# A change to a kernel

A Trainium2 kernel in raw Bass. Each change is traced through the code before it is run; then its result is given, and at the end why.

## The inputs

From the reference program:

~~~python
D_MODEL = 2048
BATCH = 1
SEQ = 512
DEPTH = 1
DEC_BATCH = 1
DEC_SEQ = 64
PAST_LEN = 128
CHUNK = 64
N_META = 16
HEAD_DIM = 64
MIX_WIDTH = D_MODEL
FOX_WIDTH = MIX_WIDTH // 2
SWA_WIDTH = MIX_WIDTH - FOX_WIDTH
N_FOX_HEADS = FOX_WIDTH // HEAD_DIM
N_SWA_HEADS = SWA_WIDTH // HEAD_DIM
N_SWA_KV = N_SWA_HEADS // 4
SWA_GROUP = N_SWA_HEADS // N_SWA_KV
SWA_KV_WIDTH = N_SWA_KV * HEAD_DIM
WINDOW = 128
WINDOW_CHUNKS = WINDOW // CHUNK
N_BUCKETS = 32
MAX_DISTANCE = 128
Q_BLOCK = 128
ALPHA = (2 * DEPTH) ** 0.25
BETA = (8 * DEPTH) ** -0.25
LN_EPS = 1e-5
NEG = -1e30
SCALE = HEAD_DIM ** -0.5
SPLIT_SIZES = (FOX_WIDTH, FOX_WIDTH, FOX_WIDTH, FOX_WIDTH, N_FOX_HEADS,
               SWA_WIDTH, SWA_KV_WIDTH, SWA_KV_WIDTH, SWA_WIDTH)
IN_COLS = sum(SPLIT_SIZES)
kernel_name = "hybrid_fox_swa_streaming_step"
_drawn_inputs = setup_inputs
def setup_inputs(seed: int = 0) -> dict:
    key = jax.random.key(seed)
    ks = jax.random.split(key, 16)
    swa_len = min(WINDOW, PAST_LEN)
    f32 = jnp.float32
    return {
        "x_prompt": jax.random.normal(ks[0], (BATCH, SEQ, D_MODEL), f32),
        "x_sample": jax.random.normal(ks[1], (DEC_BATCH, DEC_SEQ, D_MODEL), f32),
        "cache_fox_k": jax.random.normal(ks[2], (DEPTH, DEC_BATCH, PAST_LEN, N_FOX_HEADS, HEAD_DIM), f32),
        "cache_fox_v": jax.random.normal(ks[3], (DEPTH, DEC_BATCH, PAST_LEN, N_FOX_HEADS, HEAD_DIM), f32),
        "cache_fox_logf": jax.nn.log_sigmoid(2.0 + jax.random.normal(ks[4], (DEPTH, DEC_BATCH, PAST_LEN, N_FOX_HEADS), f32)),
        "cache_swa_k": jax.random.normal(ks[5], (DEPTH, DEC_BATCH, swa_len, N_SWA_KV, HEAD_DIM), f32),
        "cache_swa_v": jax.random.normal(ks[6], (DEPTH, DEC_BATCH, swa_len, N_SWA_KV, HEAD_DIM), f32),
        "meta_tokens": jax.random.normal(ks[7], (N_META, D_MODEL), f32),
        "w_in": jax.random.normal(ks[8], (DEPTH, D_MODEL, IN_COLS), f32) * D_MODEL ** -0.5,
        "b_forget": 2.0 + 0.5 * jax.random.normal(ks[9], (DEPTH, N_FOX_HEADS), f32),
        "swa_sinks": 0.5 * jax.random.normal(ks[10], (DEPTH, N_SWA_HEADS), f32),
        "rel_bias": 0.1 * jax.random.normal(ks[11], (N_BUCKETS, N_SWA_HEADS), f32),
        "w_out": jax.random.normal(ks[12], (DEPTH, MIX_WIDTH, D_MODEL), f32) * (MIX_WIDTH ** -0.5 * BETA),
        "ln_g": 1.0 + 0.05 * jax.random.normal(ks[13], (DEPTH, D_MODEL), f32),
        "ln_b": 0.02 * jax.random.normal(ks[14], (DEPTH, D_MODEL), f32),
    }
def setup_inputs(seed=0):
    import zlib
    import numpy as np
    out = dict(_drawn_inputs(seed))
    spreads = {}
    factors = {'cache_fox_k': 4.382,
     'cache_fox_v': 3.027,
     'cache_fox_logf': 8.0,
     'swa_sinks': 52.661,
     'rel_bias': 24.237,
     'ln_b': 2.793}
    for name, (base, spread) in spreads.items():
        noise = np.random.default_rng([zlib.crc32(name.encode()), seed]).standard_normal(out[name].shape)
        drawn = base * np.exp(spread * noise) if base else spread * noise
        out[name] = __import__('jax').numpy.asarray(drawn.astype(out[name].dtype))
    for name, factor in factors.items():
        out[name] = (out[name] * factor).astype(out[name].dtype)
    return out
~~~

## The kernel

This version passes the check below. Parts that the changes do not touch are left out, as marked.

~~~python
from contextlib import ExitStack
import numpy as np
import concourse.bass as bass
from concourse import mybir
F32 = mybir.dt.float32
F32R = mybir.dt.float32r
ALU = mybir.AluOpType
ACT = mybir.ActivationFunctionType
AX = mybir.AxisListType.X
P = 128
D_MODEL = 2048
SEQ, DEC_SEQ, PAST, N_META = 512, 64, 128, 16
HD, CHUNK = 64, 64
N_HEADS = 16
WINDOW = 128
N_BUCKETS, MAX_DISTANCE = 32, 128
SCALE = HD ** -0.5
# ... lines 18 to 20 left out
KO = D_MODEL // P
TOK = N_META + SEQ + DEC_SEQ
NQ = SEQ + DEC_SEQ
NEW = N_META + SEQ
C_LEN = NEW + PAST + DEC_SEQ
C_SAMPLE = NEW
KEYS = NEW + DEC_SEQ + PAST
FOX_PAIRS = SWA_PAIRS = N_HEADS // 2
# ... lines 29 to 39 left out
SLOTS = 4
# ... lines 41 to 47 left out
UNITS = [(index, head) for index in range(5) for head in range(2)]
QTILE = [3, 2, 1, 0, 4]
# ... lines 50 to 63 left out
class Fox:
    PIECES = 12
    @staticmethod
    def base(g):
        return 12 * g
    @staticmethod
    def first(u):
        return 2 * u if u < 2 else u + 2
    @staticmethod
    def keys(tile):
        return N_META + P * (tile + 1) if tile < 4 else PAST + DEC_SEQ
# ... lines 75 to 78 left out
    def blocks(tile):
# ... lines 80 to 90 left out
class Swa:
    PIECES = 10
    @staticmethod
    def base(g):
        return 10 * g + 2 * FOX_PAIRS
    @staticmethod
    def first(u):
        return u
    @staticmethod
    def keys(tile):
        return {0: N_META + P, 4: PAST + DEC_SEQ}.get(tile, 2 * P)
# ... lines 102 to 105 left out
    def blocks(tile):
# ... lines 107 to 112 left out
    def bias_parts(tile):
        if tile == 4:
            return [(0, DEC_SEQ, PAST), (DEC_SEQ, PAST, 0)]
        return [(0, Swa.keys(tile), 2 * P - Swa.keys(tile))]
    @staticmethod
    def value_blocks():
        return ([(0, N_META)] + [(N_META + P * j, P) for j in range(3)], [(N_META + 3 * P, P), (NEW, DEC_SEQ)])
    @staticmethod
    def value_copies():
        return (N_META, 0, 1, 0, 0), (P, 1, 3, 0, 1), (P, 4, 1, 1, 0), (DEC_SEQ, V_NEW, 1, 1, 1)
class Stretch:
    def __init__(self, tiles, n0, own=None, pair=None, kv=None, kind=None, g=None, kvs=None,
                 turn_before=None, keep=False, first=False, final=False):
        self.tiles, self.n0, self.own, self.pair, self.kv = tiles, n0, own, pair, kv
        self.kind, self.g, self.kvs = kind, g, kvs
        self.turn_before, self.keep, self.first, self.final = turn_before, keep, first, final
# ... lines 129 to 135 stand in the diff
        else:
            score = [u + 1 for u in range(10)]
            turn, value = [[min(u + c, self.steps - 1) for u in range(10)] for c in (4, 7)]
        self.score_at, self.turn_at, self.value_at = score, turn, value
        self.out_at = None if kind is None or keep else value[-1] + 2
        self.before_at = 0 if final else 2
        self.v_at = None
        if "v" in tiles:
            self.v_at = value[-1] + 3 if kind else 20
        self.begin = 2 * STEPS if first else 0
        self.end = max(self.steps, (self.out_at or 0) + 1)
    def at(self, plan, s):
        return [u for u in range(10) if self.kind and plan[u] == s]
    def bank(self, k, h):
        return 2 + h if self.first and k == 1 else h
    def score_bank(self, p):
# ... lines 152 to 161 stand in the diff
    with ctx:
        place = [(nc.sbuf_base + 63) // 64 * 64]
        def sb(name, shape, dt, at=None):
            size = int(np.prod(shape[1:])) * 4
            if at is None:
                at = place[0]
                place[0] += (size + 31) // 32 * 32
            return nc.alloc_sbuf_tensor_at(name, shape, dt, offset=at)
        def sem(name):
            return ctx.enter_context(nc.semaphore(name))
        xh_at = place[0]
        xh = sb("xh", [P, KO, TOK], F32R)
        xl = sb("xl", [P, KO, TOK], F32R)
        mix_parts = sb("mix_parts", [P, KO, 2 * NQ], F32R, at=xh_at)
        LOW = SEQ + 2 * DEC_SEQ
        w_raw_at = place[0]
        w_raw = [sb(f"w_raw{i}", [P, W_LEN], F32) for i in range(2)]
        wh = [sb(f"wh{i}", [P, W_LEN], F32R) for i in range(2)]
# ... lines 180 to 216 stand in the diff
        gate_terms = sb("gate_terms", [N_HEADS, 5, TOK], F32, at=gates_at)
        z, e, u1, wk, az = (gate_terms[:, i, :] for i in range(5))
        cT = sb("cT", [N_HEADS, C_LEN], F32, at=gates_at + 5 * TOK * 4)
        ones = cbc[0:16, 0, 0:TOK]
        lfT = kT[0:16, :]
        more_at, norm_at = attention_at, attention_at + 4 * 4 * W_LEN
        wh += [sb(f"wh{2 + i}", [P, W_LEN], F32R, at=more_at + 2 * i * 4 * W_LEN) for i in range(2)]
        wl += [sb(f"wl{2 + i}", [P, W_LEN], F32R, at=more_at + (2 * i + 1) * 4 * W_LEN) for i in range(2)]
        stats = sb("stats", [P, MT, NT, 6], F32, at=norm_at)
        moments = sb("moments", [P, MT, 2], F32, at=norm_at + 512)
        rstd = sb("rstd", [P, 2, MT], F32, at=norm_at + 576)
        eps = sb("eps", [P, 1], F32, at=norm_at + 640)
        sample_high = sb("sample_high", [P, 512], F32, at=norm_at + 704)
        gain = sb("gain", [P, D_MODEL], F32, at=w_raw_at)
        shift = sb("shift", [P, D_MODEL], F32, at=w_raw_at + 4 * W_LEN)
        ps = ctx.enter_context(nc.psum_tensor("ps", [P, 8, 512], F32))
# ... lines 233 to 235 left out
        rel_copies = nc.dram_tensor("rel_copies", [N_HEADS, P, REL], F32, kind="Internal").ap()
        x_loaded = [sem(f"x_loaded{i}") for i in range(X_PARTS)]
        wff_loaded, small_loaded = sem("wff_loaded"), sem("small_loaded")
        wff_high, wff_low = sem("wff_high"), sem("wff_low")
        w_half_loaded = [sem(f"w_half_loaded{i}") for i in range(4)]
        w_loaded = [sem("w_loaded0"), sem("w_loaded1")]
        x_high, x_low = sem("x_high"), sem("x_low")
        w_high, w_low = sem("w_high"), sem("w_low")
        projected = [sem("projected0"), sem("projected1")]
        evacuated = [sem("evacuated0"), sem("evacuated1")]
        gates_joined = sem("gates_joined")
        gates_summed, gate_step, gate_exp = sem("gates_summed"), sem("gate_step"), sem("gate_exp")
        c_ready, c_stored, cq_turned, cq_ready = (sem(n) for n in ("c_ready", "c_stored", "cq_turned", "cq_ready"))
        lf_stored = sem("lf_stored")
        bias_made, bias_stored, bias_copied = sem("bias_made"), sem("bias_stored"), sem("bias_copied")
        constants, ones_made = sem("constants"), sem("ones_made")
        zeros, bias_masked = sem("zeros"), sem("bias_masked")
        row_terms_loaded = sem("row_terms_loaded")
        k_cached, v_cached = sem("k_cached"), sem("v_cached")
        q_high, k_split = sem("q_high"), sem("k_split")
        kc_high, kc_split = sem("kc_high"), sem("kc_split")
        k_stored, v_stored, kept_stored = sem("k_stored"), sem("v_stored"), sem("kept_stored")
# ... lines 258 to 268 stand in the diff
        out_tile_done = sem("out_tile_done")
        out_summed, residual, stat_done = sem("out_summed"), sem("residual"), sem("stat_done")
        moments_ready, root_ready, rstd_ready, eps_ready, centred, normed = (
            sem(n) for n in ("moments_ready", "root_ready", "rstd_ready", "eps_ready", "centred", "normed"))
        sample_joined, sample_added = sem("sample_joined"), sem("sample_added")
        y_stored = sem("y_stored")
        pool_passed = sem("pool_passed")
        def whole(engine, run):
            run(Stretch("vgqk", 0, own=Fox, pair=0, kv=0, first=True))
            with engine.Fori(1, FOX_PAIRS) as g:
                run(Stretch("vgqk", 4 * g, own=Fox, pair=g, kv=g, kind=Fox, g=g - 1, kvs=g))
            for m in range(2):
                first, n0 = FOX_PAIRS + 4 * m, 4 * FOX_PAIRS + 10 * m
                run(Stretch("vgqk", n0, own=Swa, pair=first, kv=FOX_PAIRS + m, kind=Swa if m else Fox,
                            g=first - 1, kvs=FOX_PAIRS + m, turn_before=first - 2 if m else None, keep=True))
                with engine.Fori(first + 1, first + 4) as g:
                    run(Stretch("gq", 2 * g + (n0 + 2 - 2 * first), own=Swa, pair=g, kind=Swa, g=g - 1,
                                kvs=FOX_PAIRS + m + 1, turn_before=g - 2, keep=True))
# ... lines 287 to 297 left out
        def head_rows(head):
            return slice(HD * head, HD * head + HD)
# ... lines 300 to 318 left out
        def _(sp):
            sp.dma_start(wff, w_ff).then_inc(wff_loaded, 16)
            for what, i in opening:
                if what == "x":
                    sp.dma_start(x_raw[:, x_part(i), :], xT[:, x_part(i), :]).then_inc(x_loaded[i], 16)
                else:
                    slot, a = w_part(i)
                    sp.dma_start(w_raw[slot][:, a], w_all[slot, :, a]).then_inc(w_half_loaded[i], 16)
                if what == "x" and i == 1:
                    for dst, src in ((bf[:], b_f), (lfc, lf_cache), (relT, rel),
                                     (sink[:], sinks.partition_broadcast(P))):
                        sp.dma_start(dst, src).then_inc(small_loaded, 16)
            def load_weights(n, slot, halves):
                sp.wait_ge(w_high, halves)
                sp.wait_ge(w_low, halves)
                sp.dma_start(w_raw[slot][:], w_all[bass.ds(n, 1)].rearrange("a p n -> p (a n)")
                             ).then_inc(w_loaded[slot], 16)
# ... lines 336 to 340 left out
            for i, (dst, src) in enumerate(((gain, ln_g), (shift, ln_b))):
                sp.wait_ge(w_high, 2 * (W_TILES - 1 + i))
                sp.wait_ge(w_low, 2 * (W_TILES - 1 + i))
                sp.dma_start(dst[:], src.partition_broadcast(P)).then_inc(norm_loaded, 16)
# ... lines 345 to 352 left out
        def _(pool):
            pool.dma_start(kept_k, keep_k).then_inc(kept_stored, 16)
            pool.dma_start(kept_v, keep_v).then_inc(kept_stored, 16)
            nc.gpsimd.memset(ident[:], 0.0).then_inc(constants, 1)
# ... lines 357 to 362 left out
            nc.gpsimd.memset(q2[:, 2 * NQ:].bitcast(F32), 0.0).then_inc(zeros, 1)
            nc.gpsimd.memset(pt_meta[:], 0.0).then_inc(zeros, 1)
            nc.gpsimd.memset(v_nat[:, 4:6, :], 0.0).then_inc(zeros, 1)
            nc.gpsimd.memset(cq[:], 0.0).then_inc(zeros, 1)
            pool.wait_ge(constants, 4)
            pool.wait_ge(zeros, 4)
            nc.gpsimd.memset(k_low[HD:P, 0, :].bitcast(F32), 0.0).then_inc(zeros, 1)
            pool.wait_ge(zeros, 5)
            nc.gpsimd.memset(k_low[0:HD, 1, :].bitcast(F32), 0.0).then_inc(zeros, 1)
            pool.wait_ge(zeros, 6)
# ... lines 373 to 379 left out
            def load_bias(g):
                for i, (a, b, lo, hi) in enumerate(((0, CHUNK, 0, 3 * CHUNK), (CHUNK, P, CHUNK, 2 * P))):
                    base = rel_copies[bass.ds(2 * g - 2 * FOX_PAIRS, 2), a, P - 1 - a + lo:P - a + lo]
                    src = bass.AP(tensor=base.tensor, offset=base.offset,
                                  ap=[[REL - 1, b - a], [P * REL, 2], [1, hi - lo]])
                    pool.dma_start(bias[a:b, :, lo:hi], src).then_inc(row_terms_loaded, 16)
            def run(st):
                g, kv = st.pair, st.kv
                before = st.kind is not None
                if st.own is Swa and st.kind is Fox:
                    pool.dma_start(rel_copies, rel_rows.rearrange("h (o n) -> h o n", o=1)
                                   .broadcast_to([N_HEADS, P, REL])).then_inc(bias_copied, 16)
                    pool.wait_ge(bias_copied, 16)
                if kv is not None:
                    for h in range(2):
                        pool.wait_ge(evacuated[h], st.n0 + 1)
                    row = (kv if st.own is Fox else kv - FOX_PAIRS) * P
                    out = fvT if st.own is Fox else svT
                    pool.sem_inc(pool_passed, 1)
                    pool.dma_start(out[bass.ds(row, P), :], vT[:]).then_inc(v_stored, 16)
                if st.own is Fox:
                    pool.wait_ge(c_stored, 16)
                    if before:
                        pool.wait_ge(score_read, Fox.base(g))
                    pool.sem_inc(pool_passed, 1)
                    for head in range(2):
                        pool.dma_start(cbc[:, head, :], c_rows[bass.ds(2 * g + head, 1), :]
                                       .rearrange("a n -> (a n)").partition_broadcast(P)
                                       ).then_inc(row_terms_loaded, 16)
                if st.own is Swa:
                    pool.wait_ge(score_read, Swa.base(g))
                    pool.sem_inc(pool_passed, 1)
                    if st.kind is Fox:
# ... lines 413 to 417 left out
                if kv is not None:
                    if before:
                        pool.wait_ge(scored, st.kind.base(st.g) + st.kind.PIECES)
                    pool.sem_inc(pool_passed, 1)
# ... lines 422 to 428 stand in the diff
                    for h in range(2):
                        pool.wait_ge(evacuated[h], st.n0 + len(st.tiles))
                    out = fkT if st.own is Fox else skT
# ... lines 432 to 438 stand in the diff
                    pool.wait_ge(mix_low, over if m == 0 else KO)
                src = x_p[m * P:(m + 1) * P, :] if m < 4 else x_s
                pool.dma_start(rows[row_range(m), m, :], src).then_inc(rows_loaded, 16)
            for s, n in ((v_stored, KV_SETS), (k_stored, KV_SETS), (kept_stored, 2), (lf_stored, 1)):
                pool.wait_ge(s, 16 * n)
        @block.scalar
        def _(act):
            def weights_high(n, slot, half, free=None):
                raw = slot % 2
                if half == 0:
                    act.wait_ge(w_loaded[raw], 8 * (n - raw))
                    if free is not None:
                        act.wait_ge(*free)
                a = half * (W_LEN // 2)
                nc.scalar.activation(wh[slot][:, a:a + W_LEN // 2], w_raw[raw][:, a:a + W_LEN // 2],
                                     ACT.Copy).then_inc(w_high, 1)
            def evacuate(st, k, h):
                tile, n = st.tiles[k], st.n0 + k
                act.wait_ge(projected[h], n + 1)
                first, width = span(tile, h)
                src = ps[:, st.bank(k, h), 0:width]
                if tile == "g":
                    if h == 1:
                        act.wait_ge(evacuated[0], n + 1)
                    nc.scalar.activation(g_tmp[:], src, ACT.Tanh, scale=0.5).then_inc(silu_tanh, 1)
                elif tile == "q":
                    for head in range(2):
                        r = head_rows(head)
                        at = head * NQ + first - N_META
                        ins = nc.scalar.activation(q2[r, at:at + width], ps[r, st.bank(k, h), 0:width], ACT.Copy,
                                                   scale=SCALE)
                    ins.then_inc(q_high, 1)
                else:
# ... lines 472 to 481 left out
                    nc.scalar.activation(dst[:, first:first + width], src, ACT.Copy).then_inc(evacuated[h], 1)
            def cached_high(st):
                act.wait_ge(k_cached, 16 * st.kv + 16)
                for head in range(2):
                    for to in (head_rows(0), head_rows(1)):
                        ins = nc.scalar.activation(k2[to, head, TOK:], kc[head_rows(head), :], ACT.Copy)
                ins.then_inc(kc_high, 1)
            def probabilities(st, u):
                index, head = UNITS[u]
                tile, slot, n = QTILE[index], u % 5, 10 * st.g + u + 1
                act.wait_ge(max_ready, n)
                t = tb[:, u % SLOTS, 0:st.kind.keys(tile)]
                nc.scalar.activation(t, t, ACT.Exp, bias=neg_max[:, slot:slot + 1],
                                     accum_out=total[:, slot:slot + 1]).then_inc(exp_done, 1)
                if st.kind is Swa:
                    nc.scalar.activation(sink_exp[:, slot:slot + 1], sink_pair[:, head:head + 1], ACT.Exp,
# ... lines 498 to 505 stand in the diff
                    bank = st.turn_bank(p)
# ... lines 507 to 527 stand in the diff
                    if what == "x":
                        act.wait_ge(x_loaded[i], 16)
                        nc.scalar.activation(xh[:, x_part(i), :], x_raw[:, x_part(i), :], ACT.Copy
                                             ).then_inc(x_high, 1)
                    else:
                        slot, a = w_part(i)
# ... lines 534 to 539 stand in the diff
                weights_high(2, 0, 1)
                evacuate(st, 1, 0)
            def gates():
                act.wait_ge(gates_summed, 1)
                for h in range(2):
                    half = slice(h * (TOK // 2), (h + 1) * (TOK // 2))
                    ins = nc.scalar.activation(e[:, half], ps[32:48, O_BANK + h, 0:TOK // 2], ACT.Copy)
                ins.then_inc(gates_joined, 1)
                act.wait_ge(gate_step, 2)
                nc.scalar.activation(e, az, ACT.Exp, scale=-1.0).then_inc(gate_exp, 1)
                act.wait_ge(gate_step, 3)
                nc.scalar.activation(az, u1, ACT.Ln).then_inc(gate_exp, 1)
            def mixed_high(ko):
                act.wait_ge(gated, 2 * ko + 2)
                nc.scalar.activation(mix_parts[:, ko, 0:NQ], mixT[:, ko, 0:NQ], ACT.Copy).then_inc(mix_high, 1)
            def run(st):
                if st.final:
# ... lines 557 to 559 left out
                for s in range(st.begin, st.end + 1):
# ... lines 561 to 566 left out
                        n = st.n0 + k
                        weights_high(n + 1, (k + 1) % 2, r // 4,
                                     (projected[1], n))
                    for u in st.at(st.score_at, s - 1):
# ... lines 571 to 578 stand in the diff
                        out_split(weights_high, s)
                        for ko in mixed_at(s):
                            mixed_high(ko)
            whole(act, run)
            def join_sample(summed, bank):
                act.wait_ge(out_summed, summed)
                nc.scalar.activation(sample_high[P - DEC_SEQ:, :], ps[0:DEC_SEQ, bank, :], ACT.Copy
# ... lines 586 to 607 left out
        def _(dve):
# ... lines 609 to 613 left out
            def silu(st, k, h):
                dve.wait_ge(silu_tanh, 2 * st.pair + h + 1)
                nc.vector.scalar_tensor_tensor(out=at_pair(st.pair, h * (NQ // 2), NQ // 2), in0=g_tmp[:],
                                               scalar=1.0, in1=ps[:, st.bank(k, h), 0:NQ // 2], op0=ALU.add,
                                               op1=ALU.mult).then_inc(evacuated[h], 1)
            def low_parts(st, k, h):
                first, width = span(st.tiles[k], h)
                if st.tiles[k] == "q":
                    first -= N_META
                    dve.wait_ge(q_high, 2 * st.pair + h + 1)
                    for head in range(2):
                        r, other = head_rows(head), head_rows(1 - head)
                        at = slice(head * NQ + first, head * NQ + first + width)
# ... lines 627 to 630 left out
                else:
                    dve.wait_ge(evacuated[h], st.n0 + k + 1)
                    keys_low(kT[:, first:first + width], slice(first, first + width)).then_inc(k_split, 1)
# ... lines 634 to 646 left out
            def pair_constants(st):
                if st.kind is Fox:
                    nc.vector.tensor_copy(cqp[:, 0:4, :], cq[:, 0:4, bass.ds(2 * st.g, 2)]).then_inc(pair_terms, 1)
                    nc.vector.tensor_copy(cqp[:, 4, :], cq[:, 4, bass.ds(2 * st.g, 2)]).then_inc(pair_terms, 1)
                else:
                    src = sink[:, bass.ds(2 * st.g - 2 * FOX_PAIRS, 2)]
                    nc.vector.tensor_copy(sink_pair, src).then_inc(pair_terms, 1)
                    nc.vector.tensor_scalar(neg_sink, src, -1.0, None, ALU.mult).then_inc(pair_terms, 1)
                dve.wait_ge(pair_terms, 2 * st.g + 2)
            def scores(st, u):
                index, head = UNITS[u]
                tile, slot, n = QTILE[index], u % 5, 10 * st.g + u + 1
                row = tb[:, u % SLOTS, :]
                keys = st.kind.keys(tile)
                base = st.kind.base(st.g) + st.kind.first(u)
                if u >= SLOTS:
                    dve.wait_ge(turned, st.kind.base(st.g) + st.kind.first(u - SLOTS + 1))
                if u == 0:
                    dve.wait_ge(row_terms_loaded, 32 * st.g + 32)
                pieces = st.kind.score_pieces(tile)
                for i, (a, b) in enumerate(pieces):
                    dve.wait_ge(scored, base + i + 1)
# ... lines 669 to 674 left out
                    else:
                        for to, n_keys, c0 in st.kind.bias_parts(tile):
                            ins = nc.vector.tensor_tensor(row[:, to:to + n_keys], ps[:, bank, to:to + n_keys],
                                                          bias[:, head, c0:c0 + n_keys], ALU.add)
                    ins.then_inc(score_read, 1)
                dve.wait_ge(score_read, base + len(pieces))
                if st.kind is Fox:
                    own = row[:, keys - P:keys] if tile < 4 else row[:, 0:DEC_SEQ]
                    nc.vector.tensor_tensor(own, own, causal[:, 0:P if tile < 4 else DEC_SEQ], ALU.add
                                            ).then_inc(masked, 1)
                    dve.wait_ge(masked, n)
                    nc.vector.tensor_reduce(neg_max[:, slot:slot + 1], row[:, 0:keys], AX, ALU.max,
                                            negate=True).then_inc(max_ready, 1)
                else:
                    nm = neg_max[:, slot:slot + 1]
                    nc.vector.tensor_reduce(nm, row[:, 0:keys], AX, ALU.max, negate=True).then_inc(max_raw, 1)
                    dve.wait_ge(max_raw, n - 10 * FOX_PAIRS)
                    nc.vector.tensor_tensor(nm, nm, neg_sink[:, head:head + 1], ALU.min).then_inc(max_ready, 1)
# ... lines 693 to 711 stand in the diff
                    dve.wait_ge(v_turned, 2 * st.kv + bank + 1)
                    nc.vector.tensor_copy(v_nat[0:rows_, b0:b0 + n, :],
                                          ps[0:rows_, T_BANK + bank, j * P:(j + n) * P]
                                          .rearrange("p (b q) -> p b q", q=P)).then_inc(v_ready, 1)
            def bias_table():
                for a, b, bucket in bias_runs():
                    ins = nc.vector.tensor_copy(bias_rows[:, a:b],
                                                relT[:, bucket:bucket + 1].broadcast_to([16, b - a]))
# ... lines 720 to 726 stand in the diff
                for what, i in opening:
                    if what == "x":
                        dve.wait_ge(x_high, i + 1)
                        nc.vector.tensor_tensor(xl[:, x_part(i), :], x_raw[:, x_part(i), :],
                                                xh[:, x_part(i), :].bitcast(F32), ALU.subtract).then_inc(x_low, 1)
                    else:
                        slot, a = w_part(i)
                        dve.wait_ge(w_high, i + 1)
                        nc.vector.tensor_tensor(wl[slot][:, a], w_raw[slot][:, a], wh[slot][:, a].bitcast(F32),
# ... lines 736 to 741 stand in the diff
                silu(st, 1, 0)
            def gate_logs():
                dve.wait_ge(gates_joined, 1)
                for h in range(2):
                    half = slice(h * (TOK // 2), (h + 1) * (TOK // 2))
                    ins = nc.vector.scalar_tensor_tensor(
                        out=z[:, half], in0=ps[0:16, O_BANK + h, 0:TOK // 2], scalar=bf[:], in1=e[:, half],
# ... lines 749 to 751 left out
                nc.vector.scalar_tensor_tensor(out=az, in0=z, scalar=-1.0, in1=z, op0=ALU.mult,
# ... lines 753 to 759 left out
            def gate_sums():
                dve.wait_ge(gate_step, 5)
                dve.wait_ge(gate_exp, 2)
                nc.vector.scalar_tensor_tensor(out=wk, in0=az, scalar=1e-30, in1=wk, op0=ALU.max,
                                               op1=ALU.mult).then_inc(gate_step, 1)
                dve.wait_ge(gate_step, 6)
                nc.vector.scalar_tensor_tensor(out=wk, in0=wk, scalar=1.0, in1=e, op0=ALU.min,
                                               op1=ALU.mult).then_inc(gate_step, 1)
# ... lines 768 to 780 left out
            def keep_gates():
# ... lines 782 to 784 left out
                nc.vector.tensor_copy(cq[0:DEC_SEQ, 4, :], ps[0:DEC_SEQ, O_BANK, 64:80]).then_inc(cq_ready, 1)
# ... lines 786 to 792 left out
            def run(st):
# ... lines 794 to 799 left out
                for s in range(st.begin, st.end + 1):
# ... lines 801 to 809 left out
                    if st.first and s == GATES_TURNED_AT:
                        keep_gates()
                    for u in st.at(st.score_at, s):
                        scores(st, u)
# ... lines 814 to 822 stand in the diff
                        dve.wait_ge(kc_high, st.kv + 1)
                        keys_low(kc[:], slice(TOK, KEYS)).then_inc(kc_split, 1)
                    if st.final:
                        out_split(weights_low, s)
# ... lines 827 to 832 left out
            def add_residual(nt, i, m, bank):
                dve.wait_ge(out_summed, MT * nt + i + 1)
                row = at_column_tile(m, nt)
                if m == MT - 1:
                    dve.wait_ge(sample_joined, nt + 1)
                    high = sample_high[P - DEC_SEQ:, :]
                    nc.vector.tensor_tensor(high, high, ps[row_range(m), bank, :], ALU.add).then_inc(sample_added, 1)
# ... lines 840 to 843 left out
                nc.vector.scalar_tensor_tensor(out=row, in0=row, scalar=ALPHA, in1=ps[row_range(m), bank, :],
                                               op0=ALU.mult, op1=ALU.add).then_inc(residual, 1)
# ... lines 846 to 867 left out
            for i, m in enumerate(last_order):
# ... lines 869 to 876 left out
                for j in range(NORM_CUTS):
                    c = norm_cut(j)
                    nc.vector.scalar_tensor_tensor(out=rows[r, m, c], in0=rows[r, m, c], scalar=moments[r, m, 0:1],
                                                   in1=gain[r, c], op0=ALU.subtract,
                                                   op1=ALU.mult).then_inc(centred, 1)
# ... lines 882 to 885 left out
                for j in range(NORM_CUTS):
                    c = norm_cut(j)
                    dve.wait_ge(centred, NORM_CUTS * i + j + 1)
                    nc.vector.scalar_tensor_tensor(out=rows[r, m, c], in0=rows[r, m, c], scalar=rstd[r, 1, m:m + 1],
                                                   in1=shift[r, c], op0=ALU.mult, op1=ALU.add).then_inc(normed, 1)
        @block.tensor
        def _(pe):
# ... lines 893 to 899 left out
            def products(st, k, h, chunks):
                first, width = span(st.tiles[k], h)
# ... lines 902 to 909 left out
            def opening_products(st):
# ... lines 911 to 915 left out
                for i in range(X_PARTS):
                    pe.wait_ge(x_low, i + 1 if i < X_PARTS - 3 else X_PARTS)
                    if i == X_PARTS - 1:
                        pe.wait_ge(constants, 4)
                        pe.wait_ge(zeros, 6)
# ... lines 921 to 946 left out
            def score(st, u):
                index, head = UNITS[u]
                tile = QTILE[index]
                if u == 0:
                    for h in range(2):
                        pe.wait_ge(evacuated[h], st.n0)
                    pe.wait_ge(k_split, 2 * st.kvs)
                if tile == 4 and head == 0:
                    pe.wait_ge(kc_split, st.kvs)
                queries = q2[:, head * NQ + P * tile:head * NQ + P * (tile + 1)]
                if tile == 4:
                    pieces = [(NEW, KEYS)]
                elif st.kind is Swa and tile:
                    pieces = [(N_META + P * (tile - 1), N_META + P * (tile + 1))]
                else:
                    pieces = st.kind.score_pieces(tile)
                for i, (a, b) in enumerate(pieces):
                    p = st.kind.first(u) + i
                    if p >= st.depth:
                        pe.wait_ge(score_read, st.kind.base(st.g) + p - st.depth + 1)
                    out = ps[:, st.score_bank(p), 0:b - a]
                    nc.tensor.matmul(out, queries, k2[:, head, a:b], start=True, stop=False)
                    nc.tensor.matmul(out, queries, k_low[:, head, a:b], start=False, stop=True).then_inc(scored, 1)
# ... lines 970 to 976 stand in the diff
                        pe.wait_ge(gated, 2 * st.g)
                for i, piece in enumerate(st.kind.blocks(tile)):
                    p = st.kind.first(u) + i
                    if p >= st.depth:
                        pe.wait_ge(turned_read, st.kind.base(st.g) + p - st.depth + 1)
                    for j, (first, w, _) in enumerate(piece):
# ... lines 983 to 1017 stand in the diff
                        ins = nc.tensor.transpose(ps[0:w, T_BANK + bank, j * P:(j + 1) * P],
                                                  vT[:, first:first + w], ident[:])
                    ins.then_inc(v_turned, 1)
            def out_group(tile, slot, ko, m, bank):
                k4 = ko % 4
                w = slice(k4 * 512, (k4 + 1) * 512)
                if m == MT - 1:
                    both = mix_parts[:, ko, SEQ:LOW]
# ... lines 1026 to 1029 left out
                for i, (a, b) in enumerate(products):
                    ins = nc.tensor.matmul(ps[:, bank, :], a, b[slot][:, w], start=(ko == 0 and i == 0),
                                           stop=(ko == KO - 1 and i == len(products) - 1))
# ... lines 1033 to 1037 left out
            def out_step(s):
                for i in range(GROUPS * s, GROUPS * (s + 1)):
# ... lines 1040 to 1043 left out
                    if ko == 0:
                        if m < 2:
                            pe.wait_ge(evacuated[m], PROJ_TILES)
                        else:
                            pe.wait_ge(score_read if m < 4 else turned_read, Swa.base(PAIRS - 1))
                    ins = out_group(t, t % 2, ko, m, m)
                    if ko == KO - 1:
                        ins.then_inc(out_summed, 1)
                    elif ko % 4 == 3 and m == MT - 1:
                        ins.then_inc(out_tile_done, 1)
            def run(st):
                if st.first:
                    opening_products(st)
# ... lines 1057 to 1071 stand in the diff
                        project(st, k, r // 4, r % 4)
                    if st.first and s == GATES_TURNED_AT:
                        turn_gates()
                    if st.final:
                        out_step(s)
            whole(pe, run)
            with pe.Fori(1, NT - 1) as nt:
                for ko in range(KO):
                    q = ko // 4
                    out_chunk_waits(4 * nt + q, ko)
                    for m in range(MT):
# ... lines 1083 to 1085 left out
                        if ko == KO - 1:
# ... lines 1087 to 1102 left out
def kernel(x_prompt, x_sample, cache_fox_k, cache_fox_v, cache_fox_logf, cache_swa_k, cache_swa_v,
# ... lines 1104 to 1107 left out
    width = N_HEADS * HD
# ... lines 1109 to 1116 left out
    for m in range(2):
        for p in range(4):
            pair = swa[2 * (4 * m + p):2 * (4 * m + p) + 2]
            gates_queries = [columns(c, pair) for c in (sg, sq)]
            if p == 0:
                values, keys = (columns(c, (2 * m, 2 * m + 1)) for c in (sv, sk))
# ... lines 1123 to 1160 left out
    ins, args = {}, {}
# ... lines 1162 to 1183 left out
~~~

## The check

Each version is built for the chip and then run in the instruction-level simulator with its race detector on. The run must end, and the outputs must be finite and agree with the reference within bounds. A version can fail by a data race, a semaphore race, a deadlock, NaN or inf, wrong values, a read of memory that it has not written, or a refusal by the build. The simulator fills memory that was never written with NaN and refuses most reads of bytes that still belong to an earlier tile.

## Change 1, to the kernel above

~~~diff
--- before.py
+++ after.py
@@ -129,7 +129,7 @@
         self.steps = OUT_STEPS if final else STEPS * len(tiles)
         self.depth = 1 if final else 2
         if final:
-            score, turn, value = [[u + c for u in range(10)] for c in (1, 3, 5)]
+            score, turn, value = [[u + c for u in range(10)] for c in (1, 4, 5)]
         elif self.steps >= 32:
             score = [min(2 * u + 2, u + 9) for u in range(10)]
             turn, value = [[x + c for x in score] for c in (4, 7)]
@@ -152,10 +152,13 @@
         return 5 if self.final else 2 + p % 2
     def turn_bank(self, p):
         return 6 if self.final else 4 + p % 2
-    def value_bank(self, u):
-        return 7 if self.final else 6 + u % 2
-    def heads_bank(self, part):
-        return (6 if self.final else 4) + part
+    @staticmethod
+    def value_bank_before(tile):
+        return 6 if tile < 4 else 7
+    def value_bank(self, tile):
+        if self.final:
+            return 7 if tile < 4 else 5
+        return self.value_bank_before(tile)
 def build(nc, xT, w_all, w_ff, b_f, lf_cache, k_cache, v_cache, sinks, rel, keep_k, keep_v,
           x_p, x_s, ln_g, ln_b, y_p, y_s, fkT, fvT, lf_out, skT, svT, kept_k, kept_v):
     ctx = ExitStack()
@@ -180,37 +183,36 @@
         wl = [sb(f"wl{i}", [P, W_LEN], F32R) for i in range(2)]
         stage_at = place[0]
         x_raw = sb("x_raw", [P, KO, TOK], F32)
-        mixT = sb("mixT", [P, KO, TOK], F32, at=stage_at)
+        mixT = sb("mixT", [P, KO, NQ], F32, at=stage_at)
         rows = sb("rows", [P, MT, D_MODEL], F32, at=stage_at)
         attention_at = place[0] = stage_at + MT * D_MODEL * 4
-        cqp = sb("cqp", [P, 5, 2], F32)
         kT = sb("kT", [P, TOK], F32)
         vT = sb("vT", [P, TOK], F32)
         q2 = sb("q2", [P, 2 * NQ + DEC_SEQ], F32R)
         k2 = sb("k2", [P, 2, KEYS], F32R)
         k_low = sb("k_low", [P, 2, KEYS], F32R)
-        spare_at = stage_at + KO * TOK * 4
-        kc = sb("kc", [P, PAST], F32, at=spare_at)
-        pt_meta = sb("pt_meta", [P, 2, P], F32, at=spare_at + 512)
-        g_tmp = sb("g_tmp", [P, NQ // 2], F32, at=spare_at + 1536)
-        cq = sb("cq", [P, 5, N_HEADS], F32, at=spare_at + 2688)
-        sink = sb("sink", [P, N_HEADS], F32, at=spare_at + 3008)
+        spare_at = stage_at + KO * NQ * 4
+        g_tmp = sb("g_tmp", [P, NQ // 2], F32, at=spare_at)
+        kc = sb("kc", [P, PAST], F32, at=spare_at + 1152)
+        pt_meta = sb("pt_meta", [P, 3, P], F32, at=spare_at + 1664)
+        cq = sb("cq", [P, 5, N_HEADS], F32, at=spare_at + 3200)
+        sink = sb("sink", [P, N_HEADS], F32, at=spare_at + 3520)
+        small = sb("small", [P, 64], F32, at=spare_at + 3584)
+        cqp = sb("cqp", [P, 5, 2], F32, at=spare_at + 3840)
+        bf = sb("bf", [N_HEADS, 1], F32, at=spare_at + 3904)
         v_nat = sb("v_nat", [P, 7, P], F32)
         tb = sb("tb", [P, SLOTS, N_META + SEQ], F32)
-        pt = sb("pt", [P, 2, 4, P], F32)
+        pt = sb("pt", [P, 3, 4, P], F32)
         cbc_at = place[0]
         cbc = sb("cbc", [P, 2, C_LEN], F32)
         bias = sb("bias", [P, 2, 2 * P], F32, at=cbc_at)
-        o_nat = sb("o_nat", [P, 5, P], F32)
         ident = sb("ident", [P, P], F32)
         causal = sb("causal", [P, P], F32)
-        small = sb("small", [P, 64], F32)
-        bf = sb("bf", [N_HEADS, 1], F32)
         assert place[0] <= nc.sbuf_usable_end, place[0]
         neg_max, total, recip = small[:, 0:5], small[:, 8:13], small[:, 16:21]
         sink_exp, sink_pair, neg_sink = small[:, 24:29], small[:, 32:34], small[:, 34:36]
         wff_parts = sb("wff_parts", [P, KO, 3, N_HEADS], F32R, at=cbc_at + TOK * 4)
-        wff = o_nat[:, 0:2, :].rearrange("p a (b c) -> p (a b) c", c=N_HEADS)
+        wff = pt[:, 2, 0:2, :].rearrange("p a (b c) -> p (a b) c", c=N_HEADS)
         bias_rows, relT, lfc = pt[0:16, 0, 0:3, :], pt[0:16, 1, 0, 0:32], pt[0:16, 1, 1, :]
         bias_rows = bias_rows.rearrange("p a b -> p (a b)")
         gates_at = stage_at + PAIRS // 2 * TOK * 4
@@ -258,11 +260,10 @@
         pair_terms = sem("pair_terms")
         silu_tanh = sem("silu_tanh")
         scored, score_read, masked, max_ready = sem("scored"), sem("score_read"), sem("masked"), sem("max_ready")
-        max_raw, exp_done, sink_done, total_done, recip_done = (
-            sem(n) for n in ("max_raw", "exp_done", "sink_done", "total_done", "recip_done"))
+        max_raw, exp_done, sink_done, total_done, recip_done, scaled = (
+            sem(n) for n in ("max_raw", "exp_done", "sink_done", "total_done", "recip_done", "scaled"))
         turned, turned_read = sem("turned"), sem("turned_read")
-        valued, value_read = sem("valued"), sem("value_read")
-        heads_turned, gated = sem("heads_turned"), sem("gated")
+        valued, gated = sem("valued"), sem("gated")
         v_turned, v_ready = sem("v_turned"), sem("v_ready")
         mix_high, mix_low = sem("mix_high"), sem("mix_low")
         rows_loaded, norm_loaded = sem("rows_loaded"), sem("norm_loaded")
@@ -422,7 +423,7 @@
                     pool.dma_start(kc[:], k_cache[bass.ds(kv, 1)].rearrange("a p n -> p (a n)")
                                    ).then_inc(k_cached, 16)
                     if before:
-                        pool.wait_ge(valued, 10 * st.g + 10)
+                        pool.wait_ge(valued, 5 * st.g + 5)
                     pool.sem_inc(pool_passed, 1)
                     pool.dma_start(v_nat[:, V_CACHE, :], v_cache[bass.ds(kv, 1)].rearrange("a p n -> p (a n)")
                                    ).then_inc(v_cached, 16)
@@ -432,7 +433,7 @@
                     pool.sem_inc(pool_passed, 1)
                     pool.dma_start(out[bass.ds(row, P), :], kT[:]).then_inc(k_stored, 16)
             whole(pool, run)
-            over = -(-4 * D_MODEL // TOK)
+            over = -(-4 * D_MODEL // NQ)
             for m in range(MT):
                 if m in (0, 4):
                     pool.wait_ge(mix_high, over if m == 0 else KO)
@@ -498,8 +499,8 @@
                                          bias=neg_max[:, slot:slot + 1]).then_inc(sink_done, 1)
             def keep_turned(st, u):
                 tile = QTILE[UNITS[u][0]]
-                if u >= 2:
-                    act.wait_ge(valued, 10 * st.g + u - 1)
+                if u >= 3:
+                    act.wait_ge(valued, 5 * st.g + (u - 3) // 2 + 1)
                 for i, piece in enumerate(st.kind.blocks(tile)):
                     p = st.kind.first(u) + i
                     act.wait_ge(turned, st.kind.base(st.g) + p + 1)
@@ -507,21 +508,13 @@
                     full = sum(w == P for _, w, _ in piece)
                     if full:
                         src = ps[:, bank, 0:full * P].rearrange("p (b q) -> p b q", q=P)
-                        ins = nc.scalar.activation(pt[:, u % 2, 0:full, :], src, ACT.Copy)
+                        ins = nc.scalar.activation(pt[:, u % 3, 0:full, :], src, ACT.Copy)
                     if full < len(piece):
-                        ins = nc.scalar.activation(pt_meta[0:N_META, u % 2, :],
+                        ins = nc.scalar.activation(pt_meta[0:N_META, u % 3, :],
                                                    ps[0:N_META, bank, full * P:(full + 1) * P], ACT.Copy)
                     ins.then_inc(turned_read, 1)
-            def normalize(st, u):
-                index, head = UNITS[u]
-                slot, n = u % 5, 10 * st.g + u + 1
-                act.wait_ge(valued, n)
-                act.wait_ge(recip_done, n)
-                nc.scalar.activation(o_nat[:, index, HD * head:HD * head + HD], ps[:, st.value_bank(u), 0:HD],
-                                     ACT.Copy, scale=recip[:, slot:slot + 1]).then_inc(value_read, 1)
             def opening_splits(st):
                 act.wait_ge(wff_loaded, 16)
-                act.wait_ge(zeros, 6)
                 nc.scalar.activation(wff_parts[:, :, 0, :], wff, ACT.Copy).then_inc(wff_high, 1)
                 nc.scalar.activation(wff_parts[:, :, 1, :], wff, ACT.Copy).then_inc(wff_high, 1)
                 for what, i in opening:
@@ -534,6 +527,7 @@
                         act.wait_ge(w_half_loaded[i], 16)
                         nc.scalar.activation(wh[slot][:, a], w_raw[slot][:, a], ACT.Copy).then_inc(w_high, 1)
                 gates()
+                act.wait_ge(zeros, 6)
                 weights_high(2, 0, 0, (projected[1], 1))
                 evacuate(st, 0, 0)
                 evacuate(st, 0, 1)
@@ -571,8 +565,6 @@
                         probabilities(st, u)
                     for u in st.at(st.turn_at, s - 1):
                         keep_turned(st, u)
-                    for u in st.at(st.value_at, s - 1):
-                        normalize(st, u)
                     if st.kv is not None and s == CACHED_AT:
                         cached_high(st)
                     if st.final:
@@ -693,19 +685,20 @@
             def reciprocals(st, u):
                 slot, n = u % 5, 10 * st.g + u + 1
                 t, rc = total[:, slot:slot + 1], recip[:, slot:slot + 1]
-                if u >= 5:
-                    dve.wait_ge(value_read, n - 5)
                 dve.wait_ge(exp_done, n)
                 if st.kind is Swa:
                     dve.wait_ge(sink_done, n - 10 * FOX_PAIRS)
                     nc.vector.tensor_tensor(t, t, sink_exp[:, slot:slot + 1], ALU.add).then_inc(total_done, 1)
                     dve.wait_ge(total_done, n - 10 * FOX_PAIRS)
                 nc.vector.reciprocal(rc, t).then_inc(recip_done, 1)
-            def gate_heads(st, g):
-                for i, (first, width) in enumerate(((0, SEQ), (SEQ, DEC_SEQ))):
-                    dve.wait_ge(heads_turned, 2 * g + i + 1)
+                row = tb[:, u % SLOTS, 0:st.kind.keys(QTILE[UNITS[u][0]])]
+                dve.wait_ge(recip_done, n)
+                nc.vector.tensor_scalar(row, row, rc, None, ALU.mult).then_inc(scaled, 1)
+            def gate_heads(bank_of, g):
+                for i, (tile, first, width) in enumerate(((0, 0, SEQ), (4, SEQ, DEC_SEQ))):
+                    dve.wait_ge(valued, 5 * g + 4 + i)
                     m = at_pair(g, first, width)
-                    nc.vector.scalar_tensor_tensor(out=m, in0=ps[:, st.heads_bank(i), 0:width], scalar=0.5, in1=m,
+                    nc.vector.scalar_tensor_tensor(out=m, in0=ps[:, bank_of(tile), 0:width], scalar=0.5, in1=m,
                                                    op0=ALU.mult, op1=ALU.mult).then_inc(gated, 1)
             def keep_values(st):
                 for rows_, b0, n, bank, j in st.own.value_copies():
@@ -720,7 +713,6 @@
                 ins.then_inc(bias_made, 1)
             def opening_splits(st):
                 nc.vector.memset(ones, 1.0).then_inc(ones_made, 1)
-                dve.wait_ge(zeros, 6)
                 dve.wait_ge(wff_high, 2)
                 nc.vector.tensor_tensor(wff_parts[:, :, 2, :], wff, wff_parts[:, :, 0, :].bitcast(F32),
                                         ALU.subtract).then_inc(wff_low, 1)
@@ -736,6 +728,7 @@
                                                 ALU.subtract).then_inc(w_low, 1)
                 dve.wait_ge(small_loaded, 4 * 16)
                 bias_table()
+                dve.wait_ge(zeros, 6)
                 gate_logs()
                 weights_low(2, 0, 0)
                 weights_low(2, 0, 1)
@@ -814,9 +807,9 @@
                     for u in st.at(st.score_at, s - 2):
                         reciprocals(st, u)
                     if st.turn_before is not None and s == st.before_at:
-                        gate_heads(st, st.turn_before)
+                        gate_heads(st.value_bank_before, st.turn_before)
                     if s == st.out_at:
-                        gate_heads(st, st.g)
+                        gate_heads(st.value_bank, st.g)
                     if s == st.v_at:
                         keep_values(st)
                     if st.kv is not None and s == CACHED_AT:
@@ -970,7 +963,7 @@
             def turn(st, u):
                 index, head = UNITS[u]
                 tile = QTILE[index]
-                pe.wait_ge(exp_done, 10 * st.g + u + 1)
+                pe.wait_ge(scaled, 10 * st.g + u + 1)
                 if u == 0:
                     pe.wait_ge(v_ready, 4 * st.kvs)
                     if st.kind is Swa:
@@ -983,35 +976,31 @@
                         ins = nc.tensor.transpose(ps[0:w, st.turn_bank(p), j * P:(j + 1) * P],
                                                   tb[:, u % SLOTS, first:first + w], ident[:])
                     ins.then_inc(turned, 1)
-            def values(st, u):
-                index, head = UNITS[u]
+            def values(st, index):
                 tile = QTILE[index]
                 blocks = [x for piece in st.kind.blocks(tile) for x in piece]
                 pieces = len(st.kind.blocks(tile))
-                if tile == 4 and head == 0:
+                if tile == 4:
                     pe.wait_ge(v_cached, 16 * st.kvs)
-                if u >= st.depth:
-                    pe.wait_ge(value_read, 10 * st.g + u - st.depth + 1)
-                pe.wait_ge(turned_read, st.kind.base(st.g) + st.kind.first(u) + pieces)
+                    if st.final:
+                        pe.wait_ge(score_read, st.kind.base(st.g) + st.kind.PIECES)
+                if index == 0 and st.kind is Swa:
+                    pe.wait_ge(gated, 2 * st.g)
+                pe.wait_ge(turned_read, st.kind.base(st.g) + st.kind.first(2 * index + 1) + pieces)
+                first, q = (P * tile, P) if tile < 4 else (0, DEC_SEQ)
                 for j, (_, w, block_) in enumerate(blocks):
-                    weights = pt[:, u % 2, j, :] if w == P else pt_meta[:, u % 2, :]
-                    ins = nc.tensor.matmul(ps[:, st.value_bank(u), 0:HD], weights,
-                                           v_nat[:, block_, HD * head:HD * head + HD],
-                                           start=(j == 0), stop=(j == len(blocks) - 1))
+                    for head in range(2):
+                        slot = (2 * index + head) % 3
+                        moving = pt[:, slot, j, 0:q] if w == P else pt_meta[:, slot, :]
+                        ins = nc.tensor.matmul(ps[head_rows(head), st.value_bank(tile), first:first + q],
+                                               v_nat[:, block_, HD * head:HD * head + HD], moving,
+                                               start=(j == 0), stop=(j == len(blocks) - 1))
                 ins.then_inc(valued, 1)
-            def turn_heads(st, g):
-                pe.wait_ge(value_read, 10 * g + 10)
-                if g is st.turn_before:
-                    pe.wait_ge(v_ready, 4 * st.kvs)
-                for index in (3, 2, 1, 0):
-                    tile = QTILE[index]
-                    ins = nc.tensor.transpose(ps[:, st.heads_bank(0), tile * P:(tile + 1) * P], o_nat[:, index, :], ident[:])
-                ins.then_inc(heads_turned, 1)
-                nc.tensor.transpose(ps[:, st.heads_bank(1), 0:P], o_nat[:, 4, :], ident[:]).then_inc(heads_turned, 1)
             def turn_values(st):
                 for h in range(2):
                     pe.wait_ge(evacuated[h], st.n0 + 1)
                 if st.kind:
+                    pe.wait_ge(turned_read, st.kind.base(st.g) + st.kind.PIECES)
                     pe.wait_ge(gated, 2 * st.g + (0 if st.keep else 2))
                 for bank, blocks in enumerate(st.own.value_blocks()):
                     for j, (first, w) in enumerate(blocks):
@@ -1057,15 +1046,12 @@
                 for s in range(st.begin, st.end):
                     k, r = divmod(s, STEPS)
                     for u in st.at(st.value_at, s):
-                        values(st, u)
+                        if u % 2:
+                            values(st, u // 2)
                     for u in st.at(st.turn_at, s):
                         turn(st, u)
                     for u in st.at(st.score_at, s):
                         score(st, u)
-                    if st.turn_before is not None and s == st.before_at:
-                        turn_heads(st, st.turn_before)
-                    if s == st.out_at:
-                        turn_heads(st, st.g)
                     if s == st.v_at:
                         turn_values(st)
                     if k < len(st.tiles):
~~~

### Trace

1. Hunks in order.
- Final stretch: `turn` offset 3 becomes 4.
- `value_bank(tile)`: 6 for tiles 0..3, 7 for tile 4; in the final stretch 7 and 5. `heads_bank` is gone.
- SBUF: `mixT` is NQ wide; `spare_at` drops to stage+36864; `small`, `cqp`, `bf` move there; `pt` and `pt_meta` get 3 slots; `o_nat` goes; `wff` sits in `pt` slot 2.
- Semaphores: `scaled` added; `value_read`, `heads_turned` removed; `valued` counts 5 per pair.
- Pool: waits `5 * st.g + 5`; `over` uses NQ.
- ACT: `keep_turned` uses `u % 3`; `normalize` goes; the `zeros` wait moves later.
- DVE: scales `tb` in place; `gate_heads` reads the value banks; the `zeros` wait moves.
- PE: `turn` waits `scaled`; `values` puts v_nat stationary, one call per tile; `turn_heads` goes; `turn_values` waits `turned_read`.

2. Space. From `attention_at`: kT 2368, vT 2368, q2 4864, k2 5760, k_low 5760, v_nat 3584, tb 8448, pt 6144, cbc 5760, ident 512, causal 512 = 46080 bytes. The old list was 46944 (cqp 64, pt 4096, o_nat 2560, small 256, bf 32). It shrinks, so the end assertion holds.

3. Spare area, 4096 bytes. g_tmp 0..1152, kc ..1664, pt_meta 1536 ..3200, cq ..3520, sink ..3584, small ..3840, cqp ..3880, bf 3904..3908. No overlaps. Does x_raw (37888 bytes) reach in? It covers spare 0..1024, which is g_tmp only. The first g_tmp write is `evacuate(st, 1, 0)`, after `projected[0] >= 2`; PE raises `projected` only after `x_low` reaches X_PARTS, and `x_low` needed `x_high`. Both readers are finished. The early DMAs into sink and bf and the memsets of pt_meta and cq lie above 1024.

4. rows over mixT. m 0..3 take 8192 floats; 8192/576 = 14.2, so `over` = 15. m = 4 covers the spare area and waits for `mix_high`/`mix_low` = 16, which follow every gate, hence every `valued`, `scaled` and sink use. The gate terms start at 18944, above pair 7's end, 18432. `at_pair` is left out; nothing printed shows it tied to TOK.

5. wff: `pt[:, 2, 0:2, :]` is 256 floats, 16 by 16. Bias data uses slots 0 and 1. `keep_turned(2)` comes long after the opening reads. Does an early write need the moved `zeros` wait? Opening ACT/DVE writes touch wff_parts, wh, wl, xh, xl, the gate terms e and az, `ones` and pt slot 0, none memset by printed pool lines; q2, k_low and cq writes come after the new position. Pool lines 357-362 are left out.

6. Product shape. `v_nat[:, block_, 64 cols]` has K 128, M 64; the moving operand is 128 keys by q. Output is `ps[head_rows(head), bank, first:first+q]`: head 1 at partition 64, at most 512 columns. For meta, q = 128 matches pt_meta's width. Tile 4 must have only w == P blocks, since the non-full path copied only 16 rows even before. The head layout equals what the o_nat transpose gave.

7. Written bits. Head 0 and head 1 interleave with start flags in one bank. The Trainium skill's PSUM page says a first-flag clears the bank only on the quadrants written: 0-1 versus 2-3. The next tile's start clears bits of finished groups, not data. Sums stand.

8. Scaling. DVE waits `recip_done`, then scales 0:keys; PE waits `scaled`. Exp's maximum is in each row or the sink, so the sum is at least about 1 and the reciprocal finite. Recip slot reuse: `scores(u+4)` waits `turned(u)`, which needed `scaled(u)`, before `reciprocals(u+5)`. Across stretches, `scored` follows the older `turned` on PE, whose matmuls complete in order.

9. pt ring. keep_turned(3) waits valued 5g+1 (tile pair 0,1), u=5 waits 5g+2, u=9 waits 5g+4 (u 6,7). Next pair's u=0 rewrites slot 0, last read for u=9: its wait on `turned` follows values index 4 on PE. Ordered without a `valued` wait.

10. Deadlock, 32 steps: score 2,4,..16,17,18; turn +4; value +7. u=9: ACT keep at step 23 needs index 3, at PE step 23, which needs keep_turned(7), ACT step 21. Fine.
16 steps: turn u+4, value 8,10,12,14,15. keep_turned(7) at ACT 12 needs index 2 at PE 12, which needs keep_turned(5) at ACT 10. `scaled(u)` comes at DVE step u+3 after scores(u+2), whose product is at PE step u+3, before turn(u) at u+4.

11. Final stretch: score u+1, turn u+4, value u+5, depth 1, Swa with one piece each. turn(u) needs `scaled(u)` at DVE step u+3, after scores(u+2), issued at PE step u+3. An offset of 3 would have closed a cycle there; 4 breaks it. turn(u) needs keep_turned(u-1), ACT step u+4, behind probabilities(u+2): available. values index i at step 2i+6 needs keep_turned(2i+1) at ACT step 2i+6, behind probabilities(2i+4), product at PE step 2i+5, and valued i from step 2i+4. `out_split` waits are left out, but turn already coupled PE step s to ACT step s.

12. Banks 6/7 between pairs. Fox: `turn_values` waits `gated` 2g+2 before the next pair. Keep stretches: the next pair's index 0 waits `gated, 2 * st.g`; DVE gates `turn_before` at step 2 or 0 with banks 6/7. In the final stretch, turn uses bank 6: turn(0) also waits that count, printed at line 976.

13. Removed `turn_heads` waited `value_read`, clearing the turn banks. Does final score(0), bank 5, collide with keep_turned(9) of pair 14? Pair 14's values index 4 waited `turned_read` for base + 10 on PE earlier. Closed. In the final stretch tile 4's values go to bank 5, after `pe.wait_ge(score_read, ... PIECES)`. gate_heads reads bank 7 there while index 4 writes bank 5.

14. turn_values on T_BANK: its value is left out; the removed `if g is st.turn_before: pe.wait_ge(v_ready...)` before writing heads banks 4/5 points to 4. The new `turned_read` wait covers these banks, and the next turn(0) waits `v_ready`. Old O_BANK gate reads precede `scaled` on DVE.

15. v_nat: the cache DMA waits `valued` 5g+5; keep_values waits `v_turned`, which PE raises after values. norm_at data reaches pt slot 0, now last used by u=9; printed users such as sample_high follow `out_summed`, thus all gates.

16. No fault found. The riskiest new access is final tile 4's product in bank 5, shared with scores; the `score_read` wait in `values` closes it. Residual doubt lies in left-out lines (`at_pair`, `T_BANK`, `out_split`). A pass is forecast.

Verdict before the run: it passes the check (chance of passing: 84 in 100).

### Result

The version passed the check. It also gave the right result on a Trainium2 chip.

## Why change 1 passed

A near version deadlocked:

~~~text
DeadlockException: Deadlock detected!
simulate(): machine quiescent with 20 timeline(s) still parked — deadlock:
  core 0 I-1238: parked on SemWait { wait: SyncWait { sync_type: semaphore, id: 157, ant_name: Some("max_ready"), wait_mode: sem_ge_imm, wait_value: Some(153), wait_reg: None }, receive_overhead_ns: 8 }
  core 0 I-2827: parked on SemWait { wait: SyncWait { sync_type: semaphore, id: 154, ant_name: Some("scored"), wait_mode: sem_ge_imm, wait_value: Some(169), wait_reg: None }, receive_overhead_ns: 7 }
[cut]
~~~

From that version to this one:

~~~diff
--- before.py
+++ after.py
@@ -130,5 +130,5 @@
         self.depth = 1 if final else 2
         if final:
-            score, turn, value = [[u + c for u in range(10)] for c in (1, 3, 5)]
+            score, turn, value = [[u + c for u in range(10)] for c in (1, 4, 5)]
         elif self.steps >= 32:
             score = [min(2 * u + 2, u + 9) for u in range(10)]
~~~

The fragile place is the final stretch, where `turn(0)` now waits for more. Change 1 makes `turn` wait on `scaled`, which `reciprocals` raises, no longer on `exp_done`. Vector runs `scores` for plan step s first, then `reciprocals` for step s - 2. With scores at `u + 1`, its step 3 is scores(2), then reciprocals(0).

The near version put turn at `u + 3`. At tensor step 3, `turn(0)` precedes `score(2)` and waits for `scaled`. Vector reaches that increment only after scores(2), which needs `score(2)`'s product. The cycle is closed.

The message fits g = 15, u = 2. `scored` 169 is Swa base 166 + 2 + 1, vector's wait in scores(2). `max_ready` 153 is 10 * 15 + 3, ScalarE's wait in probabilities(2). The two printed waits name the vector and scalar sides; the tensor wait on `scaled` 151 is cut from the message, so it is likely.

The line that keeps this version right is `for c in (1, 4, 5)`. `turn(0)` comes at step 4, after `score(2)` at step 3. The values for odd u stay at u + 5, one step after their turn. The deciding rule, that each engine issues in written order and a blocked wait holds everything behind it, comes from the code and the message.

The trace in hindsight. The forecast was right. Step 11 decided it, and named the near version's cycle: "An offset of 3 would have closed a cycle there; 4 breaks it". Step 15 is short: "norm_at data reaches pt slot 0". With `W_LEN` taken as 2048, `norm_at` is 32768 past `attention_at` and `sample_high` covers 33472 to 35520; slot 0 ends at 35200, so it reaches 320 bytes into slot 1, last used by u = 7. The wait on `out_summed` still covers it. Step 12 is one line off: the `gated` wait in `turn` is line 977 of the kernel as printed, since the diff hunk covers 970 to 976; the wait itself is as the step says. The other recounted totals hold: 46080, 46944, 15. Steps 4 and 14 leaned on left-out `at_pair` and `T_BANK`, and step 11 on left-out `out_split` waits; the pass settles these for the simulator, and the chip run gave the right result.

To carry over. When a wait moves to a semaphore raised later on another engine, compare, for every step plan, the step of that increment and all waits issued before it with the waiting instruction's place. Check first the plan in which `turn` follows `score` most closely: here only the final stretch needed its offset changed.
